# Up-projection, seven-product block path: where partial products are held and added into the gate bank

A Trainium2 kernel in Tile, reviewed for correctness before it was run.

## The reference

~~~python
import math
import jax
import jax.numpy as jnp
from jax import lax
import numpy as np
D_MODEL = 1024
BATCH = 1
SEQ = 512
DEPTH = 1
HEAD_DIM = 64
NSA_HEADS = 8
NSA_KV_GROUPS = 2
NSA_GROUP = NSA_HEADS // NSA_KV_GROUPS
NSA_WIDTH = NSA_HEADS * HEAD_DIM
NSA_KV_WIDTH = NSA_KV_GROUPS * HEAD_DIM
CMP_BLOCK = 32
CMP_STRIDE = 16
CMP_SPAN = CMP_BLOCK // CMP_STRIDE
CMP_HIDDEN = 256
SLC_BLOCK = 64
SLC_RATIO = SLC_BLOCK // CMP_STRIDE
SLC_TOPK = 16
OVERLAP_W = (1, 2, 2, 2, 1)
WINDOW = 512
WIN_QBLOCK = 128
REL_BUCKETS = 32
REL_MAX_DIST = 128
RWKV_HEADS = 8
RWKV_WIDTH = RWKV_HEADS * HEAD_DIM
LORA_W = 64
LORA_A = 64
LORA_G = 128
GN_EPS = 64e-5
D_FF = 2816
CONV_WIDTH = 3
RMS_EPS = 1e-6
NEG_INF = -1e30
FORCE = 1e9
RWKV_SIZES = (RWKV_WIDTH, RWKV_WIDTH, RWKV_WIDTH, LORA_W, LORA_A, LORA_G)
RWKV_IN_WIDTH = sum(RWKV_SIZES)
RWKV_SPLITS = tuple(np.cumsum(RWKV_SIZES)[:-1].tolist())
IN_SIZES = (NSA_WIDTH, NSA_KV_WIDTH, NSA_KV_WIDTH, NSA_KV_WIDTH, NSA_KV_WIDTH, NSA_KV_WIDTH, NSA_KV_WIDTH,
            NSA_HEADS * 3, RWKV_IN_WIDTH, D_MODEL, D_MODEL)
IN_WIDTH = sum(IN_SIZES)
IN_SPLITS = tuple(np.cumsum(IN_SIZES)[:-1].tolist())
kernel_name = 'hybrid_nsa_rwkv7_convffn'
def rmsnorm(x, g):
    xf = x.astype(jnp.float32)
    y = xf * lax.rsqrt(jnp.mean(xf * xf, axis=-1, keepdims=True) + RMS_EPS)
    return (y * g.astype(jnp.float32)).astype(x.dtype)
def t5_bucket(dist):
    n = jnp.maximum(dist, 0)
    max_exact = REL_BUCKETS // 2
    ratio = jnp.log(jnp.maximum(n, 1).astype(jnp.float32) / max_exact) / math.log(REL_MAX_DIST / max_exact)
    large = jnp.minimum(max_exact + (ratio * (REL_BUCKETS - max_exact)).astype(jnp.int32), REL_BUCKETS - 1)
    return jnp.where(n < max_exact, n, large)
def masked_softmax(s, mask, axis):
    s = jnp.where(mask, s.astype(jnp.float32), NEG_INF)
    e = jnp.exp(s - jnp.max(s, axis=axis, keepdims=True)) * mask
    return e / jnp.maximum(jnp.sum(e, axis=axis, keepdims=True), 1e-30)
def compress_blocks(kv, pe, w1, w2):
    b, s, g, dh = kv.shape
    chunks = kv.reshape(b, s // CMP_STRIDE, CMP_STRIDE, g, dh)
    n_cmp = s // CMP_STRIDE - CMP_SPAN + 1
    blocks = jnp.concatenate([chunks[:, i:i + n_cmp] for i in range(CMP_SPAN)], axis=2)
    blocks = blocks + pe[None, None, :, None, :]
    flat = blocks.transpose(0, 1, 3, 2, 4).reshape(b, n_cmp, g, CMP_BLOCK * dh)
    return jax.nn.gelu(flat @ w1) @ w2
def nsa_mixer(q, k_c, v_c, k_s, v_s, k_w, v_w, gate, rel_bias, q_norm_g, k_norm_g,
              cmp_pe_k, cmp_w1_k, cmp_w2_k, cmp_pe_v, cmp_w1_v, cmp_w2_v):
    b, s, _ = q.shape
    G, R, dh = NSA_KV_GROUPS, NSA_GROUP, HEAD_DIM
    q = rmsnorm(q.reshape(b, s, G, R, dh), q_norm_g) * (dh ** -0.5)
    k_c, v_c, k_s, v_s, k_w, v_w = [t.reshape(b, s, G, dh) for t in (k_c, v_c, k_s, v_s, k_w, v_w)]
    t_pos = jnp.arange(s)
    bias_tab = rel_bias.reshape(REL_BUCKETS, G, R)
    kc = rmsnorm(compress_blocks(k_c, cmp_pe_k, cmp_w1_k, cmp_w2_k), k_norm_g)
    vc = compress_blocks(v_c, cmp_pe_v, cmp_w1_v, cmp_w2_v)
    n_cmp = kc.shape[1]
    blk_end = jnp.arange(n_cmp) * CMP_STRIDE + CMP_BLOCK - 1
    dist_c = t_pos[:, None] - blk_end[None, :]
    bias_c = bias_tab[t5_bucket(dist_c)].transpose(2, 3, 0, 1)
    s_c = jnp.einsum('bsgrd,bcgd->bgrsc', q, kc).astype(jnp.float32) + bias_c
    p_c = masked_softmax(s_c, dist_c >= 0, axis=-1)
    o_cmp = jnp.einsum('bgrsc,bcgd->bsgrd', p_c, vc)
    n_slc = s // SLC_BLOCK
    imp_c = jnp.sum(p_c, axis=2)
    imp_pad = jnp.pad(imp_c, ((0, 0), (0, 0), (0, 0), (CMP_SPAN - 1, CMP_SPAN)))
    imp = OVERLAP_W[0] * imp_pad[..., 0:SLC_RATIO * n_slc:SLC_RATIO]
    for o in range(1, SLC_RATIO + CMP_SPAN - 1):
        imp = imp + OVERLAP_W[o] * imp_pad[..., o:o + SLC_RATIO * n_slc:SLC_RATIO]
    blk = jnp.arange(n_slc)[None, :]
    cur = (t_pos // SLC_BLOCK)[:, None]
    forced = (blk == 0) | (blk == cur) | (blk == cur - 1)
    score = jnp.where(forced, FORCE, jnp.where(blk <= cur, imp, -FORCE))
    n_sel = min(SLC_TOPK, n_slc)
    _, idx = lax.top_k(score, n_sel)
    sel_valid = idx <= cur
    nq = s // SLC_BLOCK
    k_blocks = rmsnorm(k_s, k_norm_g).reshape(b, n_slc, SLC_BLOCK, G, dh).transpose(0, 3, 1, 2, 4)
    v_blocks = v_s.reshape(b, n_slc, SLC_BLOCK, G, dh).transpose(0, 3, 1, 2, 4)
    gather = jax.vmap(jax.vmap(lambda blocks, ix: blocks[ix]))
    gi = jnp.arange(G).reshape(1, G, 1, 1, 1, 1)
    ri = jnp.arange(R).reshape(1, 1, R, 1, 1, 1)
    def slc_block(args):
        q_b, idx_b, val_b, t_b = args
        k_sel = gather(k_blocks, idx_b)
        v_sel = gather(v_blocks, idx_b)
        kpos = idx_b[..., None] * SLC_BLOCK + jnp.arange(SLC_BLOCK)
        dist = t_b[:, None, None] - kpos
        mask = (val_b[..., None] & (dist >= 0))[:, :, None]
        bias = bias_tab[t5_bucket(dist)[:, :, None], gi, ri]
        sc = jnp.einsum('bcgrd,bgcnld->bgrcnl', q_b, k_sel).astype(jnp.float32) + bias
        p = masked_softmax(sc, mask, axis=(-2, -1))
        return jnp.einsum('bgrcnl,bgcnld->bcgrd', p, v_sel)
    q_ch = jnp.moveaxis(q.reshape(b, nq, SLC_BLOCK, G, R, dh), 1, 0)
    idx_ch = jnp.moveaxis(idx.reshape(b, G, nq, SLC_BLOCK, n_sel), 2, 0)
    val_ch = jnp.moveaxis(sel_valid.reshape(b, G, nq, SLC_BLOCK, n_sel), 2, 0)
    t_ch = t_pos.reshape(nq, SLC_BLOCK)
    o_slc = jnp.moveaxis(lax.map(slc_block, (q_ch, idx_ch, val_ch, t_ch)), 0, 1).reshape(b, s, G, R, dh)
    nw = s // WIN_QBLOCK
    k_pad = jnp.pad(rmsnorm(k_w, k_norm_g), ((0, 0), (WINDOW, 0), (0, 0), (0, 0)))
    v_pad = jnp.pad(v_w, ((0, 0), (WINDOW, 0), (0, 0), (0, 0)))
    def win_block(args):
        q_b, i = args
        start = i * WIN_QBLOCK
        kw = lax.dynamic_slice_in_dim(k_pad, start, WIN_QBLOCK + WINDOW, axis=1)
        vw = lax.dynamic_slice_in_dim(v_pad, start, WIN_QBLOCK + WINDOW, axis=1)
        t_b = start + jnp.arange(WIN_QBLOCK)
        s_b = start - WINDOW + jnp.arange(WIN_QBLOCK + WINDOW)
        dist = t_b[:, None] - s_b[None, :]
        mask = (dist >= 0) & (dist < WINDOW) & (s_b[None, :] >= 0)
        bias = bias_tab[t5_bucket(dist)].transpose(2, 3, 0, 1)
        sc = jnp.einsum('bqgrd,bkgd->bgrqk', q_b, kw).astype(jnp.float32) + bias
        p = masked_softmax(sc, mask, axis=-1)
        return jnp.einsum('bgrqk,bkgd->bqgrd', p, vw)
    q_wch = jnp.moveaxis(q.reshape(b, nw, WIN_QBLOCK, G, R, dh), 1, 0)
    o_win = jnp.moveaxis(lax.map(win_block, (q_wch, jnp.arange(nw))), 0, 1).reshape(b, s, G, R, dh)
    gt = jax.nn.sigmoid(gate.reshape(b, s, G, R, 3).astype(jnp.float32))
    o = gt[..., 0:1] * o_cmp + gt[..., 1:2] * o_slc + gt[..., 2:3] * o_win
    return o.reshape(b, s, NSA_WIDTH)
def rwkv7_mixer(p_in, mu, w0, w2, a0, a2, g2, k_k, k_a, r_k, ln_g, ln_b):
    b, s, _ = p_in.shape
    H, N = RWKV_HEADS, HEAD_DIM
    shifted = jnp.pad(p_in, ((0, 0), (1, 0), (0, 0)))[:, :-1]
    xl = p_in + (shifted - p_in) * mu
    r, k, v, xw, xa, xg = jnp.split(xl, RWKV_SPLITS, axis=-1)
    w = -jax.nn.softplus(-(w0 + jnp.tanh(xw) @ w2)) - 0.5
    decay = jnp.exp(-jnp.exp(w.astype(jnp.float32)))
    a = jax.nn.sigmoid(a0 + xa @ a2)
    g = jax.nn.sigmoid(xg) @ g2
    heads = lambda t: t.reshape(b, s, H, N).astype(jnp.float32)
    r, k, v, a, decay = heads(r), heads(k), heads(v), heads(a), heads(decay)
    kk = k * k_k.reshape(H, N).astype(jnp.float32)
    kk = kk / jnp.maximum(jnp.sqrt(jnp.sum(kk * kk, axis=-1, keepdims=True)), 1e-12)
    k = k * (1.0 + (a - 1.0) * k_a.reshape(H, N).astype(jnp.float32))
    xs = tuple(jnp.moveaxis(t, 1, 0) for t in (r, decay, k, v, -kk, kk * a))
    def step(state, inp):
        r_t, w_t, k_t, v_t, a_t, b_t = inp
        sa = jnp.einsum('bhij,bhj->bhi', state, a_t)
        state = state * w_t[:, :, None, :] + sa[..., None] * b_t[:, :, None, :] + v_t[..., None] * k_t[:, :, None, :]
        return state, jnp.einsum('bhij,bhj->bhi', state, r_t)
    state0 = jnp.zeros((b, H, N, N), jnp.float32)
    _, y = lax.scan(step, state0, xs)
    y = jnp.moveaxis(y, 0, 1)
    mean = jnp.mean(y, axis=-1, keepdims=True)
    var = jnp.mean(jnp.square(y - mean), axis=-1, keepdims=True)
    y = (y - mean) * lax.rsqrt(var + GN_EPS) * ln_g.reshape(H, N) + ln_b.reshape(H, N)
    y = y + jnp.sum(r * k * r_k, axis=-1, keepdims=True) * v
    return y.reshape(b, s, RWKV_WIDTH) * g
def conv_ffn(h, w_up, conv_w, conv_b, w_down):
    u = h @ w_up
    s = u.shape[1]
    up = jnp.pad(u, ((0, 0), (CONV_WIDTH - 1, 0), (0, 0)))
    c = conv_b + conv_w[0] * up[:, 0:s]
    for j in range(1, CONV_WIDTH):
        c = c + conv_w[j] * up[:, j:j + s]
    val, gate = jnp.split(c, 2, axis=-1)
    return (jax.nn.silu(gate) * val) @ w_down
def setup_inputs(seed: int = 0) -> dict:
    key = jax.random.key(seed)
    ks = iter(jax.random.split(key, 40))
    L, D = DEPTH, D_MODEL
    def nrm(shape, scale):
        return scale * jax.random.normal(next(ks), shape, jnp.float32)
    def unif(shape, lo, hi):
        return jax.random.uniform(next(ks), shape, jnp.float32, lo, hi)
    return {
        'x': nrm((BATCH, SEQ, D), 1.0),
        'attn_norm_g': 1.0 + nrm((L, D), 0.1),
        'w_in': nrm((L, D, IN_WIDTH), D ** -0.5),
        'rel_bias': nrm((REL_BUCKETS, NSA_HEADS), 0.5),
        'q_norm_g': 1.0 + nrm((L, HEAD_DIM), 0.1),
        'k_norm_g': 1.0 + nrm((L, HEAD_DIM), 0.1),
        'cmp_pe_k': nrm((L, CMP_BLOCK, HEAD_DIM), 0.1),
        'cmp_w1_k': nrm((L, CMP_BLOCK * HEAD_DIM, CMP_HIDDEN), (CMP_BLOCK * HEAD_DIM) ** -0.5),
        'cmp_w2_k': nrm((L, CMP_HIDDEN, HEAD_DIM), CMP_HIDDEN ** -0.5),
        'cmp_pe_v': nrm((L, CMP_BLOCK, HEAD_DIM), 0.1),
        'cmp_w1_v': nrm((L, CMP_BLOCK * HEAD_DIM, CMP_HIDDEN), (CMP_BLOCK * HEAD_DIM) ** -0.5),
        'cmp_w2_v': nrm((L, CMP_HIDDEN, HEAD_DIM), CMP_HIDDEN ** -0.5),
        'rwkv_mu': unif((L, RWKV_IN_WIDTH), 0.0, 1.0),
        'rwkv_w0': unif((L, RWKV_WIDTH), -6.0, -1.0),
        'rwkv_w2': nrm((L, LORA_W, RWKV_WIDTH), 0.5 * LORA_W ** -0.5),
        'rwkv_a0': nrm((L, RWKV_WIDTH), 0.1),
        'rwkv_a2': nrm((L, LORA_A, RWKV_WIDTH), 0.5 * LORA_A ** -0.5),
        'rwkv_g2': nrm((L, LORA_G, RWKV_WIDTH), LORA_G ** -0.5),
        'rwkv_k_k': 0.85 + nrm((L, RWKV_WIDTH), 0.05),
        'rwkv_k_a': 1.0 + nrm((L, RWKV_WIDTH), 0.05),
        'rwkv_r_k': nrm((L, RWKV_HEADS, HEAD_DIM), 0.1),
        'rwkv_ln_g': 1.0 + nrm((L, RWKV_WIDTH), 0.1),
        'rwkv_ln_b': nrm((L, RWKV_WIDTH), 0.01),
        'w_proj_a': nrm((L, NSA_WIDTH, D), NSA_WIDTH ** -0.5),
        'w_proj_b': nrm((L, RWKV_WIDTH, D), RWKV_WIDTH ** -0.5),
        'w_out': nrm((L, D, D), D ** -0.5),
        'ffn_norm_g': 1.0 + nrm((L, D), 0.1),
        'w_up': nrm((L, D, 2 * D_FF), D ** -0.5),
        'conv_w': nrm((L, CONV_WIDTH, 2 * D_FF), CONV_WIDTH ** -0.5),
        'conv_b': nrm((L, 2 * D_FF), 0.01),
        'w_down': nrm((L, D_FF, D), D_FF ** -0.5),
    }
def reference(x, attn_norm_g, w_in, rel_bias, q_norm_g, k_norm_g, cmp_pe_k, cmp_w1_k, cmp_w2_k,
              cmp_pe_v, cmp_w1_v, cmp_w2_v, rwkv_mu, rwkv_w0, rwkv_w2, rwkv_a0, rwkv_a2, rwkv_g2,
              rwkv_k_k, rwkv_k_a, rwkv_r_k, rwkv_ln_g, rwkv_ln_b, w_proj_a, w_proj_b, w_out,
              ffn_norm_g, w_up, conv_w, conv_b, w_down):
    for l in range(DEPTH):
        h = rmsnorm(x, attn_norm_g[l])
        proj = h @ w_in[l]
        q, k_c, v_c, k_s, v_s, k_w, v_w, nsa_gate, rwkv_in, gate_a, gate_b = jnp.split(proj, IN_SPLITS, axis=-1)
        o_a = nsa_mixer(q, k_c, v_c, k_s, v_s, k_w, v_w, nsa_gate, rel_bias, q_norm_g[l], k_norm_g[l],
                        cmp_pe_k[l], cmp_w1_k[l], cmp_w2_k[l], cmp_pe_v[l], cmp_w1_v[l], cmp_w2_v[l])
        o_b = rwkv7_mixer(rwkv_in, rwkv_mu[l], rwkv_w0[l], rwkv_w2[l], rwkv_a0[l], rwkv_a2[l], rwkv_g2[l],
                          rwkv_k_k[l], rwkv_k_a[l], rwkv_r_k[l], rwkv_ln_g[l], rwkv_ln_b[l])
        merged = jax.nn.sigmoid(gate_a) * (o_a @ w_proj_a[l]) + jax.nn.sigmoid(gate_b) * (o_b @ w_proj_b[l])
        x = x + (merged @ w_out[l]).astype(x.dtype)
        h2 = rmsnorm(x, ffn_norm_g[l])
        x = x + conv_ffn(h2, w_up[l], conv_w[l], conv_b[l], w_down[l]).astype(x.dtype)
    return x
_drawn_inputs = setup_inputs
def setup_inputs(seed=0):
    import zlib
    import numpy as np
    out = dict(_drawn_inputs(seed))
    spreads = {}
    factors = {'q_norm_g': 6.843,
     'k_norm_g': 6.13,
     'cmp_pe_k': 8.0,
     'cmp_pe_v': 2.992,
     'rwkv_w2': 7.876,
     'rwkv_a0': 4.49,
     'rwkv_k_k': 31.966,
     'rwkv_k_a': 3.553,
     'rwkv_ln_b': 8.0,
     'conv_b': 7.97,
     'rel_bias': 2.797}
    for name, (base, spread) in spreads.items():
        noise = np.random.default_rng([zlib.crc32(name.encode()), seed]).standard_normal(out[name].shape)
        drawn = base * np.exp(spread * noise) if base else spread * noise
        out[name] = jnp.asarray(drawn.astype(out[name].dtype))
    for name, factor in factors.items():
        out[name] = (out[name] * factor).astype(out[name].dtype)
    return out
~~~

## The kernel before

This version gave wrong values:

~~~text
output 0 (1, 512, 1024): relative error 2.365e-01 (under 2e-2 is asked for); farthest at (0, 275, 962): -0.9695724248886108 for 1.5702133178710938
~~~

Parts that the change does not touch are left out, as marked.

~~~python
import functools
import itertools
import math
from contextlib import ExitStack
import numpy as np
import concourse.bass as bass
import concourse.tile as tile
from concourse import mybir
from concourse._compat import with_exitstack
F32 = mybir.dt.float32
F32R = mybir.dt.float32r
I32 = mybir.dt.int32
AF = mybir.ActivationFunctionType
ALU = mybir.AluOpType
AX = mybir.AxisListType
PSUM = bass.MemoryType.PSUM
DRAM = bass.MemoryType.DRAM
S = 512
D = 1024
NT = S // 128
KT = D // 128
DH = 64
H = 8
NH2 = H // 2
C = 64
NCH = S // C
DFF = 2816
NF = DFF // 128
NFH = NF // 2
NCMP = 31
NEG = -1e30
NGA = 1
NGB = 7
DECAY = math.exp(-0.5)
O_Q, O_KC, O_VC, O_KS, O_VS, O_KW, O_VW, O_GATE, O_RWKV, O_GA, O_GB = (
    0, 512, 640, 768, 896, 1024, 1152, 1280, 1304, 3096, 4120)
W_SW = O_RWKV - O_KS
ROWS = {}
# ... lines 39 to 44 left out
NROWS = _n
NR0 = ROWS["ffn_norm_g"][0]
DBG = {}
# ... lines 48 to 69 left out
def hybrid_block(ctx: ExitStack, tc: tile.TileContext, A: dict, out: bass.AP):
    nc = tc.nc
    v, sc, te = nc.vector, nc.scalar, nc.tensor
    NWARM = 15
# ... lines 74 to 78 left out
    cp = ctx.enter_context(tc.tile_pool(name="const", bufs=1))
    ps = ctx.enter_context(tc.tile_pool(name="psum", bufs=1, space=PSUM))
    hp = ctx.enter_context(tc.tile_pool(name="hT", bufs=1))
    dp = ctx.enter_context(tc.tile_pool(name="dram", bufs=1, space=DRAM))
    wp = ctx.enter_context(tc.tile_pool(name="w", bufs=1))
    def pool(name, side="left"):
        cm = tc.tile_pool(name=name, bufs=1, side=side)
# ... lines 86 to 88 left out
    def bank(tag, bufs, shape=(128, 512)):
        return ps.tile(list(shape), F32, name="ps_" + tag, tag=tag, bufs=bufs)
# ... lines 91 to 111 left out
    kc = cp.tile([128, 416], F32, name="kc")
    ident, mask, ones, cmask = kc[:, 0:128], kc[:, 128:256], kc[:, 256:384], kc[:, 384:416]
    prm = cp.tile([128, NROWS], F32, name="prm")
    cw = cp.tile([128, 4, 2 * NF], F32, name="cw")
    xp_cm, xp = pool("x")
    xt = xp.tile([128, NT, D], F32, name="xt")
    eps1 = xp.tile([128, 1], F32, name="eps1")
    v.memset(eps1, 1e-6)
    one = xp.tile([128, 1], F32, name="one")
    v.memset(one, 1.0)
    warm = xp.tile([128, 128], F32, name="warm")
    v.memset(warm, 1.0)
    act(one, one, AF.Sqrt)
    pr0 = xp.tile([8, 128], F32, name="pr0")
# ... lines 126 to 130 left out
    pra = xp.tile([NR0, 128], F32, name="pra")
# ... lines 132 to 137 left out
    ang = cp.tile([128, 8], F32, name="ang")
# ... lines 139 to 144 left out
    def rstd(ap, n, eps=1e-6, tag=""):
        p, w = ap.shape
        m, y = (cp.tile([128, 32], F32, name=k, tag=k + tag, bufs=2)[0:p, 0:w] for k in ("rs_m", "rs_y"))
# ... lines 148 to 168 left out
    def norm_tiles(pool_):
        return (cp.tile([128, NT, 2], F32, name="ss", tag="ss"),
                [pool_.tile([128, D], F32, name="h", tag="h", bufs=NT) for _ in range(NT)])
    hh = hp.tile([128, KT, S], F32R, name="hh", tag="hh")
    hl = hp.tile([128, KT, S], F32R, name="hl", tag="hl")
    order = [f for i in range(NFH) for f in (i, NFH + i)]
    QUARTERED = (5, 7, 9, 11, 13, 15, 17)
    def weight_tiles():
# ... lines 177 to 221 left out
    def wload():
# ... lines 223 to 226 left out
        else:
# ... lines 228 to 230 left out
            else:
                raw = wp.tile([128, kt, n], F32, name="raw", tag=f"raw{next(slots) % 3}", bufs=1)
# ... lines 233 to 246 left out
    def wsplit_():
        if loads:
# ... lines 249 to 260 left out
            else:
                hi = wp.tile([128, kt, n], F32R, name="whi", tag="whi", bufs=2)
# ... lines 263 to 266 left out
                lo = wp.tile([128, kt, n], F32R, name="wlo", tag="wlo", bufs=2)
            low = eng.tensor_tensor(lo, raw, hi.bitcast(F32), op=ALU.subtract)
            if behind:
                tc.add_manual_dep(low.ins, behind.pop().ins.name, mybir.DependencyInfo(
# ... lines 271 to 280 left out
    ssx = xp.tile([128, NT], F32, name="ssx")
# ... lines 282 to 285 left out
    def rstd1(r):
        m, y, z = (xp.tile([128, 1], F32, name=k, tag=k, bufs=2) for k in ("rx_m", "rx_y", "rx_z"))
# ... lines 288 to 292 left out
    omm = cp.tile([128, 14], F32, name="omm")
    w0h, kah, a0h, oma = (cp.tile([128, 4], F32, name=k) for k in ("w0h", "kah", "a0h", "oma"))
    with tc.manual_schedule(engines={getattr(mybir.EngineType, e) for e in ("PE", "Activation", "DVE", "Pool")}):
# ... lines 296 to 298 left out
        hi = wp.tile([128, KT, 128], F32R, name="whi", tag="whi", bufs=2)
        lo = wp.tile([128, KT, 128], F32R, name="wlo", tag="wlo", bufs=2)
# ... lines 301 to 369 left out
    AR = mp.tile([128, NH2, NCH, 2, C], F32, name="AR", tag="AR")
    AB = abp.tile([128, NCH, NH2, 2, 128], F32, name="AB")
    BKT = rp.tile([128, NCH, NH2, 2, DH], F32, name="BKT")
    UV = rp.tile([128, NCH, NH2, 2, DH], F32, name="UV")
    BO = gp.tile([128, 4, S], F32, name="BO", tag="BO")
    PC = rp.tile([128, NH2, NCH], F32, name="PC")
    sg = gp.tile([128, S], F32, name="sg", tag="sg")
    g2 = gp.tile([128, 512], F32, name="g2", tag="g2")
    scanm = tp.tile([128, NCH, C], F32, name="scanm")
    v.memset(scanm, 1.0)
    v.memset(scanm[:, :, 0:1], 0.0)
    wa = tp.tile([128, 512], F32, name="wa")
# ... lines 382 to 388 left out
    def t2(name, bufs=1):
        return tp.tile([128, S], F32, name=name, tag=name, bufs=bufs)
# ... lines 391 to 396 left out
    prb = tp.tile([NROWS - NR0, 128], F32, name="prb")
# ... lines 398 to 408 left out
    cr = tp.tile([88, 2, 128], F32, name="cr")
# ... lines 410 to 424 left out
    qg8 = cp.tile([128, 1], F32, name="qg8")
    L = {}
    def front(p):
# ... lines 428 to 442 left out
        ep = tp.tile([128, NCH, C + 1], F32, name="ep", tag="ep", bufs=2)
# ... lines 444 to 479 left out
    def vectors(p):
# ... lines 481 to 485 left out
        bh = tp.tile([128, NCH, 3, C], F32, name="bh", tag="bh")
# ... lines 487 to 540 left out
    spare = sgp.tile([128, 2, 1024], F32R, name="spare", tag="sg0")
    sg1 = sgp.tile([128, 4, S], F32, name="sg1", tag="sg1")
    tp_cm, tp = pool("rinv")
    ABq = [AB.rearrange("p c a r t -> p (c a) r t")[:, :, g, :] for g in range(2)]
    inv = tp.tile([128, 2, 32, 32], F32, name="inv", tag="inv")
# ... lines 546 to 553 left out
    for k in range(31):
        m, n = 31 - k, k + 1
        tm = tp.tile([128, 256], F32, name="Tm", tag="Tm")
# ... lines 557 to 604 left out
    QK = m2.tile([128, 4096], F32, name="QK", tag="QK")
# ... lines 606 to 608 left out
    vt = m2.tile([128, NT, 2, 128], F32, name="vt")
    gts = m2.tile([128, NT, 24], F32, name="gts")
    qss = m2.tile([128, NT, 8], F32, name="qss")
    kss = m2.tile([128, 2, NT, 2], F32, name="kss")
    KC = m2.tile([128, 2, 2, 32], F32R, name="KC")
# ... lines 614 to 633 left out
    vd = dp.tile([8, 16 * 385], F32, name="vd")
# ... lines 635 to 658 left out
    sg0 = sgp.tile([128, 4, S], F32, name="sg0", tag="sg0")
# ... lines 660 to 715 left out
    def compress():
# ... lines 717 to 731 left out
        kcs = cp.tile([32, 2], F32, name="kcs")
# ... lines 733 to 783 left out
    def group_norm(c0, Ys):
        n1 = tp.tile([128, H], F32, name="n1", tag="n1", bufs=2)
# ... lines 786 to 789 left out
        sq = tp.tile([128, H, DH], F32, name="sq", tag="o", bufs=2)
# ... lines 791 to 798 left out
        o = tp.tile([128, NH2, 128], F32, name="o", tag="o", bufs=2)
# ... lines 800 to 826 left out
    BT = ABf[:, 0:H * S].rearrange("p (h n) -> p h n", h=H)
    tb = [ABf[:, S * (H + m):S * (H + m) + S] for m in range(KT)]
    BC = cp.tile([128, 2, 2, 2, 56], F32, name="BC")
# ... lines 830 to 848 left out
    with tc.manual_schedule(engines={mybir.EngineType.PE, mybir.EngineType.SP}):
        M0 = Ys = gn = None
        X = pb()
        x_own(0, X)
        next(fill, None)
        for c in range(NCH):
            Y = pa()
# ... lines 856 to 862 left out
            Xs = tp.tile([128, NH2, DH], F32, name="Xs", tag="Xs", bufs=2)
            v.tensor_copy(Xs, X[:, 0:256].rearrange("p (a d) -> p a d", d=DH))
            next(fill, None)
            U = pb()
            if c < NCH - 1:
                X = pb()
# ... lines 869 to 876 left out
            if c < NCH - 1:
# ... lines 878 to 881 left out
                M1 = tp.tile([128, NH2, DH], F32, name="M", tag="M", bufs=2)
# ... lines 883 to 893 left out
            if c % 2 == 0:
                Ys = tp.tile([128, H, DH], F32, name="Ys", tag="Ys", bufs=2)
# ... lines 896 to 916 left out
    qst = qk.tile([128, H, S], F32R, name="qst")
    KH = qk.tile([128, 2, 2, S], F32R, name="KH")
    KL = qk.tile([128, 2, 2, S], F32R, name="KL")
# ... lines 920 to 939 left out
    def after(inst, other):
        tc.add_manual_dep(inst.ins, other.ins.name, mybir.DependencyInfo(
# ... lines 942 to 948 left out
    KTS = {mybir.EngineType.PE}
    with tc.manual_schedule(engines=KTS):
        obT = mp.tile([128, 2, NH2, S], F32R, name="obT", tag="AR")
# ... lines 952 to 969 left out
    sC2 = gp.tile([128, 512], F32, name="sC2", tag="sg").rearrange("p (a h n) -> p a h n", a=2, n=32)
    at_cm, at = pool("att")
    Vr = at.tile([128, 4, 2, 128], F32, name="Vr")
    sq = gp.tile([128, 384], F32, name="sq", tag="g2")
# ... lines 974 to 1006 left out
    oaT = m2.tile([128, 2, NH2, S], F32R, name="oaT", tag="QK")
    ev = [0]
    Ps, PTk, maxima = {}, {}, []
    PTs = hp.tile([128, 8, S], F32, name="PTs", tag="hh")
    Pb = [at.tile([128, 4 * S], F32, name="P0"), gp.tile([128, 4 * S], F32, name="P1", tag="BO")]
    P23 = hp.tile([128, 2, 4 * S], F32, name="P23", tag="hl")
    Pb += [P23[:, 0], P23[:, 1]]
    def evac(pt):
        PT = PTs[:, ev[0] % 8]
# ... lines 1016 to 1021 left out
    def compressed(qt):
# ... lines 1023 to 1028 left out
        mx = at.tile([128, H], F32, name="mx", tag="mx", bufs=2)
# ... lines 1030 to 1054 left out
    def scores(u, n, mid=()):
        qt, g, bs = u
        qs = slice(128 * qt, 128 * qt + 128)
        N = 128 * (qt + 1)
        R = 4 * len(bs)
        P = Pb[units.index(u) % 4][:, 0:R * N].rearrange("p (r n) -> p r n", n=N)
        nm = at.tile([128, 8], F32, name="nm", tag="nm", bufs=2)
        sm = at.tile([128, 8], F32, name="sm", tag="sm", bufs=2)
# ... lines 1063 to 1084 left out
    def scale(u):
        qt, g, bs = u
        P, sm = Ps[u]
        R = 4 * len(bs)
# ... lines 1089 to 1101 left out
    def quarter_values(u):
        qt, g, bs = u
        N = 128 * (qt + 1)
# ... lines 1105 to 1107 left out
        T = quarters[u].rearrange("p (b a r n) -> p b r a n", b=2, a=2, n=N)
# ... lines 1109 to 1128 left out
    def turns(u):
        qt, g, bs = u
        P, _ = Ps.pop(u)
# ... lines 1132 to 1139 left out
    def values(u):
        qt, g, bs = u
        qs = slice(128 * qt, 128 * qt + 128)
        O = Ob[:, 256 * g:256 * g + 256]
        PT = PTk.pop(u)
# ... lines 1145 to 1175 left out
            if i < 8:
                mid = [lambda: None, functools.partial(scale, units[i + 1])]
                if i == 0:
                    mid.insert(1, functools.partial(compressed_t, 3))
                scores(units[i + 2], nfill[i], mid)
            elif i == 8:
                scores(units[10], nfill[i], [lambda: None, functools.partial(scale, units[9])])
                scale(units[10])
            elif i == 9:
                scores(units[11], nfill[i], [functools.partial(quarter_turns, units[10], (0, 1))])
                scale(units[11])
                quarter_turns(units[11], (0, 1))
            else:
                filler(nfill[i])
            if i in (1, 5, 7):
                run(compressed({1: 2, 5: 1, 7: 0}[i]))
            if u in quarters:
                quarter_values(u)
            else:
                values(u)
        filler(100)
    dbg("oaT", oaT.bitcast(F32))
    close(at_cm)
    close(qk_cm)
    me_cm, me = pool("merge")
    mpad = me.tile([128, 48], F32, name="mpad")
    v.memset(mpad, 0.0)
    mTl = me.tile([128, KT, S], F32R, name="mTl")
    mTh = mp.tile([128, KT, S], F32R, name="mTh", tag="AR")
    for m in range(KT):
        cs = slice(128 * m, 128 * m + 128)
        pA = dense_fm(oaT[:, 0], oaT[:, 1], 4)
        ta = me.tile([128, S], F32, name="ta", tag="ta", bufs=2)
        stt(ta, siga[m], 1.0, pA, ALU.add, ALU.mult)
        tt(ta, ta, tb[m], ALU.add)
        act(mTh[:, m], ta)
        tt(mTl[:, m], ta, mTh[:, m].bitcast(F32), ALU.subtract)
    close(ab_cm)
    close(gp_cm)
    h2_cm, h2p = pool("h2", "right")
    hh = h2p.tile([128, KT, S], F32R, name="hh2")
    hl = h2p.tile([128, KT, S], F32R, name="hl2")
    hpad = h2p.tile([128, 32], F32, name="hpad")
    v.memset(hpad, 0.0)
    xr_cm, xr = pool("x1", "right")
    x1 = xr.tile([128, NT, D], F32, name="x1")
    sc.dma_start(x1, x_in.rearrange("(t p) d -> p t d", p=128))
    nt_cm, ntp = pool("nt")
    ss, hs = norm_tiles(ntp)
    Wh = hp.tile([128, KT, 512], F32R, name="Wh", tag="hh")
    Wl = hp.tile([128, KT, 512], F32R, name="Wl", tag="hl")
    x1d = dp.tile([2, 128, NT, 512], F32, name="x1d")
    ssr = ntp.tile([128, NT], F32, name="ssr")
    gn2 = cols("ffn_norm_g")
    def add(t, hf, bank_):
        cs = slice(512 * hf, 512 * hf + 512)
        tt(x1[:, t, cs], x1[:, t, cs], bank_, ALU.add)
        square_sums(ss, hs[t], x1, t, hf)
        if hf:
            for half in range(2):
                nc.sync.dma_start(x1d[half, :, t], x1[:, t, 512 * half:512 * half + 512])
    def norm2(pair):
        t = 2 * pair
        r = ssr[:, t:t + 2]
        tt(r, ss[:, t:t + 2, 0], ss[:, t:t + 2, 1], ALU.add)
        rstd(r, D)
        act(hs[t], x1[:, t], AF.Copy, scale=r[:, 0:1])
        ts(hs[t + 1], x1[:, t + 1], r[:, 1:2], None)
    bo = dense_tok(512, mTh, mTl)
    for t in range(NT):
        add(t, 0, bo[t])
    for i in range(KT // 2):
        raw = loads.pop(0)[0]
        act(Wh[:, 2 * i:2 * i + 2], raw)
        tt(Wl[:, 2 * i:2 * i + 2], raw, Wh[:, 2 * i:2 * i + 2].bitcast(F32), ALU.subtract)
        wload()
    wsplit()
    wload()
    wsplit()
    with tc.manual_schedule(engines=KTS):
        for t in range(NT):
            qs = slice(128 * t, 128 * t + 128)
            p = mmb()
            for w in (Wh, Wl):
                for k in range(KT):
                    mm(p, mTh[:, k, qs], w[:, k], w is Wh and k == 0, w is Wl and k == KT - 1)
                    if w is Wh:
                        mm(p, mTl[:, k, qs], w[:, k], False, False)
            add(t, 1, p)
            if t == 1:
                norm2(0)
            if t == 2:
                pair_transposes(gn2, hh, hl, hs, 0)
        norm2(1)
        lead = [mmb(), mmb()]
        tiles = [ahead.pop(0) for _ in range(2)]
        for pair in range(2):
            cs = slice(256 * pair, 256 * pair + 256)
            if pair:
                pair_transposes(gn2, hh, hl, hs, 1)
            for k in range(KT):
                for (hi, _), p in zip(tiles, lead):
                    mm(p[:, cs], hi[:, k], hh[:, k, cs], pair == 0 and k == 0, False)
                    mm(p[:, cs], hi[:, k], hl[:, k, cs], False, False)
            for (_, lo), p in zip(tiles, lead):
                for k in range(KT):
                    mm(p[:, cs], lo[:, k], hh[:, k, cs], False, pair == 1 and k == KT - 1)
    wload()
    wsplit()
    close(nt_cm)
    close(me_cm)
    close(sg_cm)
    close(m2_cm)
    close(mp_cm)
    close(xr_cm)
    fp_cm, fp = pool("ffn")
    hB = hp.tile([128, 4096], F32, name="hB", tag="hl")
    s4 = hB[:, 0:256 * NFH].rearrange("p (k n) -> p k n", k=NFH)
    tmp = hB[:, 256 * NFH:256 * (NFH + 3)].rearrange("p (k n) -> p k n", k=3)
    split = [fp.tile([128, 2, NFH, 256], F32R, name=f"s{j}", tag=f"s{j}") for j in range(4)]
    right = fp.tile([128, NFH, 512], F32, name="right", tag="right")
    def conv(p, f, i):
        c = cgv[i]
        act(c, p, AF.Identity, scale=cw[:, 2, f:f + 1], bias=cw[:, 3, f:f + 1])
        stt(c[:, 1:], p[:, :-1], cw[:, 1, f:f + 1], c[:, 1:])
        stt(c[:, 2:], p[:, :-2], cw[:, 0, f:f + 1], c[:, 2:])
        return c
    TS = hp.tile([128, 2, 4, 2, 256], F32R, name="TS", tag="hh")
    def sum_parts(j, kh):
        if kh:
            return TS[:, 0, j], TS[:, 1, j]
        return split[j][:, 0, NFH - 2:NFH], split[j][:, 1, NFH - 2:NFH]
    def token_sums():
        for kh in range(2):
            def total(o, K, i):
                ks, ns = slice(4 * K + 2 * kh, 4 * K + 2 * kh + 2), slice(256 * i, 256 * i + 256)
                tt(o, hh[:, ks, ns].bitcast(F32), hl[:, ks, ns].bitcast(F32), ALU.add)
            x, y, z, w = [right[:, i].rearrange("p (k n) -> p k n", k=2) for i in range(3, 7)]
            total(x, 0, 1)
            total(y, 1, 1)
            tt(y, x, y, ALU.add)
            yield
            total(z, 0, 0)
            tt(x, z, x, ALU.subtract)
            tt(z, y, z, ALU.subtract)
            yield
            total(w, 1, 0)
            tt(w, w, z, ALU.subtract)
            for j, o in enumerate((y, z, x, w)):
                hi, lo = sum_parts(j, kh)
                act(hi, o)
                tt(lo, o, hi.bitcast(F32), ALU.subtract)
                if j % 2:
                    yield
    def moving(j, k):
        if j < 0:
            K, i = {-1: (0, 0), -2: (1, 0), -3: (1, 1)}[j]
            ns = slice(256 * i, 256 * i + 256)
            return hh[:, 4 * K + k, ns], hl[:, 4 * K + k, ns]
        hi, lo = sum_parts(j, k // 2)
        return hi[:, k % 2], lo[:, k % 2]
    def halves(hi, lo, x):
        act(hi, x)
        tt(lo, x, hi.bitcast(F32), ALU.subtract)
    def two_quarters():
        return [wp.tile([128, 2, 4, 128], F32R, name=k, tag=k, bufs=2) for k in ("whi", "wlo")]
    def by_quarter(w):
        return w.rearrange("p (q k) n -> p q k n", q=2)
    def first_quarters(top, low):
        b11, b12, b21, b22 = top[:, 0:4], top[:, 4:8], low[:, 0:4], low[:, 4:8]
        hi, lo = two_quarters()
        d = pb().rearrange("p (k n) -> p k n", k=4)
        tt(d, b22, b12, ALU.subtract)
        tt(b12, b12, b11, ALU.subtract)
        halves(hi, lo, by_quarter(top))
        tt(b11, b22, b12, ALU.subtract)
        t3 = [split[j][:, :, NFH - 3].rearrange("p q (k n) -> p q k n", k=2) for j in range(2)]
        halves(*t3, by_quarter(d))
        return b11, low, (hi, lo), t3
    def quartered():
        t2, low, (h0, l0), (h3, l3) = ahead.pop(0)
        b21 = low[:, 0:4]
        G, V, W = mmb(), mmb(), pa()[:, 0:256]
        U = hB[:, 256 * (NFH + 3):256 * (NFH + 5)]
        def product(o, hi, lo, j, start=False):
            his, los = ([w[:, k] if len(w.shape) == 3 else w[:, k // 2, k % 2] for k in range(4)] for w in (hi, lo))
            for k in range(4):
                mh, ml = moving(j, k)
                if start and k == 0:
                    te.matmul(o, lhsT=his[k], rhs=mh, start=True, stop=False, skip_group_check=True)
                else:
                    mm_on(o, his[k], mh, False)
                mm_on(o, his[k], ml, False)
            for k in range(4):
                mm_on(o, los[k], moving(j, k)[0], False)
        wload()
        h1, l1 = two_quarters()
        halves(h1[:, 0], l1[:, 0], t2)
        halves(h1[:, 1], l1[:, 1], b21)
        product(W, h0[:, 0], l0[:, 0], -1, True)
        act(G[:, 0:256], W)
        product(V[:, 0:256], h0[:, 1], l0[:, 1], 0, True)
        act(V[:, 256:512], V[:, 0:256])
        h2, l2 = two_quarters()
        tt(b21, b21, t2, ALU.subtract)
        halves(h2, l2, by_quarter(low))
        product(W, h1[:, 0], l1[:, 0], 1)
        act(U[:, 0:256], W)
        product(G[:, 0:256], h1[:, 1], l1[:, 1], -2)
        wsplit()
        product(W, h3, l3, 2)
        act(G[:, 256:512], W)
        act(U[:, 256:512], W)
        product(V[:, 0:256], h2[:, 1], l2[:, 1], 3)
        product(G[:, 256:512], h2[:, 0], l2[:, 0], -3)
        tt(V, V, U, ALU.add)
        return G, V
    def sums(i, lf, rt):
        l0, l1, r0, r1 = lf[:, 0:256], lf[:, 256:512], rt[:, 0:256], rt[:, 256:512]
        s1, s2, s3 = (tmp[:, j] for j in range(3))
        tt(s3, l0, l1, ALU.subtract)
        tt(s1, l1, r1, ALU.add)
        tt(s2, s1, l0, ALU.subtract)
        tt(s4[:, i], r0, s2, ALU.subtract)
        for w, x in zip(split, (l0, s1, s2, s3)):
            act(w[:, 0, i], x)
            tt(w[:, 1, i], x, w[:, 0, i].bitcast(F32), ALU.subtract)
    w_down = A["w_down"][0]
    CH = [(0, 2), (2, 2), (4, 2), (6, 2), (8, 1), (9, 2)]
    def places():
        yield from (0, 1, 2, 3)
        while True:
            yield from (0, 1, 2, 4, 5, 3)
    items, fetch = [], []
    for js, last, froms in (((1, 5, 6), (1, 6, 5), ((1, 0, 0), (5, 0, 1), (6, 1, 1))),
                            ((7, 3), (7, 3), ((7, 0, 1), (3, 1, 1))), ((2, 4), (2, 4), ((2, 1, 0),))):
        for c, n in CH:
            items += [(j, c, n) for j in (last if c + n == NFH else js)]
            at = {q[0]: k for k, q in enumerate(items) if q[1] == c}
            last_of = {1: (1, 5), 5: (5, 6), 6: (0, 6), 7: (7, 7), 3: (3, 7), 2: (2, 4)}
            fetch += [(*f, c, n, tuple(at[q] if q else 0 for q in last_of[f[0]])) for f in froms]
    raws, turns3, turn, place, start, users = {}, itertools.count(), places(), [], [], [(-1, -1)] * 6
    def load_next():
        if not start:
            start.append(next(slots) % 3)
            place.append(next(turn))
        i = place[0]
        if not fetch or len(ready) <= users[i][0] or len(summed) <= users[i][1] or (i > 3 and not T2):
            return False
        j, kh, fh, c, n, users[i] = fetch.pop(0)
        place[0] = next(turn)
        if i < 3:
            raw = wp.tile([128, n, 512], F32, name="raw", tag=f"raw{(start[0] + i) % 3}", bufs=1)
        else:
            o = {3: 2048, 4: 0, 5: 1024}[i]
            raw = hA[:, o:o + 512 * n].rearrange("p (k n) -> p k n", k=n)
        r0 = 128 * (NFH * kh + c)
        nc.sync.dma_start(raw, w_down[r0:r0 + 128 * n, 512 * fh:512 * fh + 512].rearrange("(k p) n -> p k n", p=128))
        raws[j, c] = raw
        return True
    def parts(x, n):
        if next(turns3) % 3 < 2:
            hi = wp.tile([128, n, 512], F32R, name="whi", tag="whi", bufs=2)
            lo = wp.tile([128, n, 512], F32R, name="wlo", tag="wlo", bufs=2)
        else:
            hi, lo = (dn.tile([128, 1024 + p_], F32R, name=k, tag=k)[:, 0:512 * n].rearrange("p (k n) -> p k n", k=n)
                      for k, p_ in (("whi3", 0), ("wlo3", 32)))
        act(hi, x)
        tt(lo, x, hi.bitcast(F32), ALU.subtract)
        return hi, lo
    summed = []
    def difference():
        j, c, n = items[len(summed)]
        x = raws.get((j, c))
        if j == 1 and items[len(summed) + 1][0] == 6 or j == 5 and (5, c) not in T1:
            T1.add((5, c))
            y = raws[5, c]
            tt(y, y, raws[1, c], ALU.subtract)
        if j == 6:
            t = T2[0][:, c:c + n]
            tt(t, x, raws[5, c], ALU.subtract)
            x = t
        elif j == 7:
            tt(x, raws[3, c], x, ALU.subtract)
        elif j == 4:
            t = T2[0][:, c:c + n]
            tt(t, raws[2, c], t, ALU.subtract)
            x = t
        summed.append(x)
    T1 = set()
    turnsb = itertools.count()
    def halves_of(hi, lo, x):
        act(hi, x)
        tt(lo, x, hi.bitcast(F32), ALU.subtract)
        return hi, lo
    def operand(j, c, n):
        if j in (1, 5, 6, 7):
            w = split[(1, 5, 6, 7).index(j)]
            return w[:, 0, c:c + n], w[:, 1, c:c + n]
        if j == 2:
            return split[0][:, 0, c:c + n], split[0][:, 1, c:c + n]
        x = s4[:, c:c + n] if j == 3 else right[:, c:c + n, 256:512]
        i = next(turnsb) % 5
        return halves_of(*(Sb[0][:, i, q, 0:256 * n].rearrange("p (k n) -> p k n", k=n) for q in range(2)), x)
    ready, T2, Sb, X1 = [], [], [], []
    def prepare():
        k = len(ready)
        j, c, n = items[k]
        while len(summed) < min(k + 2, len(items)):
            difference()
        ready.append((parts(summed[k], n), operand(j, c, n)))
    def spare_half(c, n):
        halves_of(split[0][:, 0, c:c + n], split[0][:, 1, c:c + n], right[:, c:c + n, 0:256])
    spent.append(load_next)
    left = None
    tsums, cgv = token_sums(), [*(right[:, i] for i in range(NFH - 3, NFH)), hB[:, 256 * (NFH - 3):256 * (NFH - 1)]]
    for n_, f in enumerate(order):
        if n_ == QUARTERED[-1] + 1:
            hA = hp.tile([128, 4096], F32, name="hA", tag="hh")
            cgv = [hA[:, 512 * i:512 * i + 512] for i in range(4)]
        two = quartered() if n_ in QUARTERED else lead if n_ == 0 else None
        cg = conv(two[0] if two else dense_fm(hh, hl), NF + f, n_ % 2)
        act(cg, cg, AF.Silu)
        cv = conv(two[1] if two else dense_fm(hh, hl), f, 2 + n_ % 2)
        for _ in range(2):
            next(tsums, None)
        if n_ == NF - 1:
            while load_next():
                pass
            prepare()
            while load_next():
                pass
        if n_ % 2 == 0:
            tt(cv, cv, cg, ALU.mult)
            left = cv
        else:
            tt(right[:, f - NFH], cv, cg, ALU.mult)
            sums(f - NFH, left, right[:, f - NFH])
    close(h2_cm)
    dn_cm, dn = pool("down", "right")
    T2.append(dn.tile([128, NFH, 512], F32, name="T2"))
    BX, BY, BZ = [pa(), pa()], [pb(), pb()], [mmb(), mmb()]
    pbank = {1: BX, 2: BX, 5: BY, 3: BY, 6: BZ, 7: BZ, 4: BZ}
    def add_out(t, hf, x, cs=slice(0, 512), queue=None):
        o = X1[0][:, hf, t, cs]
        tt(o, o, x, ALU.add)
        if queue:
            queue.dma_start(out[0][128 * t:128 * t + 128, 512 * hf + cs.start:512 * hf + cs.stop], o)
    def product(k):
        j, c, n = items[k]
        (th, tl), (sh, sl) = ready[k]
        b = pbank[j]
        opens, ends, again = j in (1, 5, 6) and c == 0, c + n == NFH, j in (2, 3, 4, 7)
        tail = k == len(items) - 1
        for i in range(2):
            qs = slice(128 * i, 128 * i + 128)
            pieces = [(b[i], slice(0, 512), opens)]
            if tail and i == 1:
                rest = pb()
                pieces = [(b[i][:, 0:256], slice(0, 256), False), (rest[:, 0:256], slice(256, 512), True)]
            for o, cs, st in pieces:
                go = mm if not again or (tail and cs.start) else lambda o, l, r, start, stop: mm_on(o, l, r, stop)
                for x in range(n):
                    go(o, sh[:, x, qs], th[:, x, cs], st and x == 0, False)
                    go(o, sl[:, x, qs], th[:, x, cs], False, False)
                for x in range(n):
                    go(o, sh[:, x, qs], tl[:, x, cs], False, ends and x == n - 1)
        if not ends:
            return
        if j == 1:
            ev.append(hA[:, 3072:4096].rearrange("p (i n) -> p i n", i=2))
            for i in range(2):
                act(ev[0][:, i], b[i])
        elif j == 6:
            for i in range(2):
                tt(b[i], b[i], ev[0][:, i], ALU.add)
                act(ev[0][:, i], b[i])
            Sb.append(fp.tile([128, 5, 2, 512], F32R, name="Sb", tag="s2"))
        elif j == 5:
            XP = fp.tile([128, 10, 512], F32, name="XP", tag="s1")
            X1.append(XP[:, 0:8].rearrange("p (h t) n -> p h t n", h=2))
            ev.append(XP[:, 8:10])
            for i in range(2):
                act(ev[1][:, i], b[i])
                tt(b[i], b[i], ev[0][:, i], ALU.add)
        elif j == 7:
            for i in range(2):
                add_out(2 + i, 1, b[i], queue=nc.gpsimd)
        elif j == 3:
            for i in range(2):
                add_out(i, 1, b[i], queue=nc.gpsimd)
        elif j == 2:
            for i in range(2):
                add_out(i, 0, b[i], queue=nc.sync)
        else:
            add_out(2, 0, b[0], queue=nc.sync)
            add_out(3, 0, b[1][:, 0:256], slice(0, 256), nc.sync)
            add_out(3, 0, b[1][:, 256:512], slice(256, 512))
            add_out(3, 0, rest[:, 0:256], slice(256, 512), sc)
    ev = []
    AHEAD = 2
    with tc.manual_schedule(engines=KTS | {mybir.EngineType.DVE, mybir.EngineType.Activation}):
        for k in range(len(items)):
            while len(ready) < min(k + 1 + AHEAD, len(items)):
                prepare()
                while load_next():
                    pass
            if k >= 2:
                j, c, n = items[k - 2]
                if j == 1 and c < CH[-1][0]:
                    spare_half(c, n)
                elif j == 3 and c == CH[0][0]:
                    spare_half(*CH[-1])
            product(k)
            if items[k][0] == 3 and items[k][1] == 0:
                for hf in (1, 0):
                    nc.sync.dma_start(X1[0][:, hf], x1d[hf])
# ... lines 1593 to 1597 left out
_INS = ['x', 'attn_norm_g', 'w_in', 'rel_bias', 'q_norm_g', 'k_norm_g', 'cmp_pe_k', 'cmp_w1_k', 'cmp_w2_k',
# ... lines 1599 to 1601 left out
def kernel(**inputs):
# ... lines 1603 to 1609 left out
    for n, a in given.items():
        arrays[f"in_{n}_dram"] = a
        aps[n] = nc.dram_tensor(f"in_{n}_dram", a.shape, mybir.dt.from_np(a.dtype), kind="ExternalInput").ap()
    o = nc.dram_tensor("out_0_dram", (1, S, D), F32, kind="ExternalOutput").ap()
# ... lines 1614 to 1618 left out
~~~

## The change

The quartered up-projection builds the gate and value outputs from seven Winograd products instead of eight. The earlier form copied shared partial sums into PSUM bank `G` and let later matmuls accumulate on them. This version keeps the first partial sum in spare SBUF columns of `hB` and reuses the one already in `U`. It adds both to `G` with VectorE once the matmuls are done, so the result no longer depends on matmuls adding to data written by ScalarE.

~~~diff
--- before.py
+++ after.py
@@ -1372,9 +1372,9 @@
         h1, l1 = two_quarters()
         halves(h1[:, 0], l1[:, 0], t2)
         halves(h1[:, 1], l1[:, 1], b21)
         product(W, h0[:, 0], l0[:, 0], -1, True)
-        act(G[:, 0:256], W)
+        T1_=hB[:, 256*(NFH-1):256*NFH]; act(T1_, W)
         product(V[:, 0:256], h0[:, 1], l0[:, 1], 0, True)
         act(V[:, 256:512], V[:, 0:256])
         h2, l2 = two_quarters()
         tt(b21, b21, t2, ALU.subtract)
@@ -1383,13 +1383,14 @@
         act(U[:, 0:256], W)
         product(G[:, 0:256], h1[:, 1], l1[:, 1], -2)
         wsplit()
         product(W, h3, l3, 2)
-        act(G[:, 256:512], W)
         act(U[:, 256:512], W)
         product(V[:, 0:256], h2[:, 1], l2[:, 1], 3)
         product(G[:, 256:512], h2[:, 0], l2[:, 0], -3)
         tt(V, V, U, ALU.add)
+        tt(G[:, 0:256], G[:, 0:256], T1_, ALU.add)
+        tt(G[:, 256:512], G[:, 256:512], U[:, 256:512], ALU.add)
         return G, V
     def sums(i, lf, rt):
         l0, l1, r0, r1 = lf[:, 0:256], lf[:, 256:512], rt[:, 0:256], rt[:, 256:512]
         s1, s2, s3 = (tmp[:, j] for j in range(3))
~~~

## The check

The check is the build for the chip, then a run in the instruction-level simulator with its race detector on. The run must end, and the outputs must be finite and agree with the reference within bounds. The ways it can end:

A. it passes
B. a data race: two accesses to the same memory (SBUF, PSUM or DRAM) that nothing orders, a PSUM bank conflict among them
C. a semaphore race: a wait that different increments can meet, or an increment or clear that is not ordered with a wait and can change what the wait sees
D. deadlock or hang: instructions wait on each other for ever, whether the build finds the cycle, the simulator stops, or the run times out
E. NaN or inf turns up in an output or on the way
F. wrong values: finite, but they differ from the reference by more than the check allows
G. a read of memory that was never written or still holds another tile's data, or an access out of bounds
H. the build refuses the kernel: no space, an operand or instruction that the hardware rules do not allow, or a check of the builder such as low-precision accumulation
I. the chip stops the program with an error

## The review, before the run

**Algebra.** With b11, b12 in `top` and b21, b22 in `low`, `token_sums` gives S1, S2, S3, S4 for j = 0..3.
- `W` holds P1, then P1+P6, then P1+P6+P7 = U3.
- `G[:, 0:256]` should be P1 + P2. `G[:, 256:512]` should be U3 − P4, the sign coming from `tt(b21, b21, t2, ALU.subtract)`.
- `V` should be P5+P3+U2 and P5+U3.

The two new adds supply the missing P1 and U3. The formulas are therefore right, provided the matmuls leave only P2 and −P4 in `G`.

**Scratch `T1_`.** `hB[:, 256*(NFH-1):256*NFH]` is columns 2560:2816, which is `s4[:, 10]`.
- That row is written only by `sums(10)` at n_ = 21, and the last quartered trip is n_ = 17.
- `cgv[3]` is 2048:2560, `tmp` is 2816:3584 and `U` is 3584:4096, so nothing overlaps.
- Reuse between trips lies within one tile, and Tile orders it.
- `T1_` does not collide with the set `T1`. Safe.

**`U` and `V`.** `act(U[:, 256:512], W)` still captures U3 before its use. `V[:, 0:256]` opens with `start=True`. `V[:, 256:512]` is only a ScalarE copy plus `U`. Safe.

**Operand rules.** Each new add has one PSUM input and one SBUF input, all fp32 and 256 wide. Legal.

**Slots.** `G` is now first written after `V`, so the two swap places in the `mmb` order. Both are consumed by `conv` as before, and no circular wait appears. Tile's dependencies order PE against ScalarE and VectorE on these banks.

**First write of bank `G`: the least trusted place.** Before the change, `act(G[:, 0:256], W)` and `act(G[:, 256:512], W)` defined both halves. Both are gone. The first accesses are now `product(G[:, 0:256], h1[:, 1], l1[:, 1], -2)` and `product(G[:, 256:512], h2[:, 0], l2[:, 0], -3)`.

Neither passes `start=True`, so every matmul goes through `mm_on`. Its body is not shown. Its use for continuing `W`, and for the `again` products of the down-projection, shows that it accumulates.

The Trainium skill's PSUM page says that a matmul without the first flag adds where the written bit is set and overwrites only where it is clear. VectorE and ScalarE writes do not change the bits.

`G` is a rotated bank, not a clean one. Earlier full-width products leave all 512 columns set. Even a bank last used as `V` has columns 0:256 set by its own start matmul. The lower half therefore always adds onto the earlier occupant.

The old failure fits this rule. If `mmb` has three slots, two tiles per n_ make `G` land on the previous trip's `V` bank from n_ = 7 on. There the start matmul cleared columns 256:512 and never set them again. The seed U3 was then overwritten for tokens 256 and up, and the reported worst element is token 275.

In the new order under the same assumption, n_ = 5 gives V slot 1 and G slot 2. Then n_ = 6 uses slots 0 and 1, and n_ = 7 gives V slot 2 and G slot 0. `G` would then sit on a bank last filled by a full 512-column product, so both halves pick up stale pre-activations.

**Size.** Seven of 22 hidden chunk pairs get a gate off by a term about as large as the gate itself. That puts the output error in the tenths, far above 2e-2. The stale data are ordinary finite sums, so NaN is unlikely.

**How it would surface.** If the simulator counts the accumulate's read of the old bytes as a read of another tile's data, it stops there instead. If it cleared the written bits for each new tile, the code would be right. The old error's size and its place in the upper token half speak for bits that persist.

Chances: A 0.10, B 0.02, C 0.01, D 0.02, E 0.02, F 0.63, G 0.17, H 0.02, I 0.01.

Forecast: F.

## The result

The version read memory that it had not written, or went out of bounds.

~~~text
RuntimeError: Attempt to read data for psum tensor ps_mm_5546 (id: 266) accessed memory that's potentially conflicting with
  - ps_mm_5415 (line 90, id: 262)
~~~

## The repair

A later version passed the same check. Against the failing version:

~~~diff
--- before.py
+++ after.py
@@ -1375,19 +1375,19 @@
         product(W, h0[:, 0], l0[:, 0], -1, True)
         T1_=hB[:, 256*(NFH-1):256*NFH]; act(T1_, W)
         product(V[:, 0:256], h0[:, 1], l0[:, 1], 0, True)
         act(V[:, 256:512], V[:, 0:256])
         h2, l2 = two_quarters()
         tt(b21, b21, t2, ALU.subtract)
         halves(h2, l2, by_quarter(low))
         product(W, h1[:, 0], l1[:, 0], 1)
         act(U[:, 0:256], W)
-        product(G[:, 0:256], h1[:, 1], l1[:, 1], -2)
+        product(G[:, 0:256], h1[:, 1], l1[:, 1], -2, True)
         wsplit()
         product(W, h3, l3, 2)
         act(U[:, 256:512], W)
         product(V[:, 0:256], h2[:, 1], l2[:, 1], 3)
         product(G[:, 256:512], h2[:, 0], l2[:, 0], -3)
         tt(V, V, U, ALU.add)
         tt(G[:, 0:256], G[:, 0:256], T1_, ALU.add)
         tt(G[:, 256:512], G[:, 256:512], U[:, 256:512], ALU.add)
         return G, V
~~~

## Why

**The fault.** `G` is taken fresh on every trip by `G, V, W = mmb(), mmb(), pa()[:, 0:256]`. In the old version the first access to each half was a ScalarE copy, `act(G[:, 0:256], W)` for one and `act(G[:, 256:512], W)` for the other. Together they wrote all 512 columns, so each half's bytes belonged to the new tile before a matmul touched that half.

The change deletes both copies and adds the same values later with VectorE. The first access to `G` is now `product(G[:, 0:256], h1[:, 1], l1[:, 1], -2)`.

That call leaves `start` at its default `False`. In `product`, the `te.matmul(..., start=True, ...)` branch is skipped and even the k = 0 matmul goes through `mm_on`. The body of `mm_on` is not shown, but it is what continues `W` and `V`, so it accumulates.

**How the message comes about.** The Trainium skill's PSUM page says that a matmul without the first flag adds where the written bit is set and overwrites where it is clear. The tiles of this tag share rotated banks. Columns 0:256 have their bits set by the earlier uses that the code shows, whether that was a full-width product or a `V` with its own start matmul.

The first matmul into `G` must therefore fetch the old sum. That sum still belongs to the earlier tile in the slot, and nothing of the new tile has been written there. The simulator refuses such a read.

The text fits. Both names, `ps_mm_5546` and `ps_mm_5415`, have the prefix that `bank` gives to one tag, and the "line 90" given for `ps_mm_5415` is the `return ps.tile(...)` in `bank`. The message speaks of an attempt "to read data for psum tensor". The VectorE reads of `G` come only after the matmuls, and `V` opens with `True`, so `G`'s first accumulate is the read that remains.

**The repair.** It is one argument: `product(G[:, 0:256], h1[:, 1], l1[:, 1], -2, True)`. The k = 0 matmul now clears the written bits of the bank and overwrites columns 0:256. The other matmuls of that product add onto data of this tile.

`G` is 512 fp32 wide, which is one 2 KiB bank, and its matmuls have 128 output partitions, which is all four quadrants. The clear therefore covers columns 256:512 as well. `product(G[:, 256:512], h2[:, 0], l2[:, 0], -3)` still has no start flag, yet it finds clear bits and overwrites. The repaired version passes with that line unchanged, so one start serves both halves.

This is a cure and not a silencing of the check. The stale term is no longer added, and the values agree with the reference.

The scratch `T1_`, the reuse of `U[:, 256:512]` and the two VectorE adds stay as they were in the passing version. They have nothing to do with the failure.

**Not settled.** The message names no instruction and no trip. The number of slots behind `mmb` is in lines left out, so which product filled `ps_mm_5415` cannot be counted. What the values would have been had the simulator gone on is not run.

## On a chip

Yes. By the skill's PSUM page the written bits and the old data stay in the bank, so the matmuls without the first flag would add what the bank's earlier tile left into the gate wherever the bit is set, which includes columns 0:256, with no error raised and wrong values in the output. This rests on that page and the code; no chip run is shown.

## The review in hindsight

The review found the place and the mechanism. It said that "Neither passes `start=True`" and that the lower half "always adds onto the earlier occupant". It then forecast F at 0.63 and left G at 0.17.

The step that went wrong is the choice between F and G under "How it would surface." Its last sentence, "The old error's size and its place in the upper token half speak for bits that persist," is a sound argument against bits cleared for each new tile, and so against a pass. It does not favour F over G: persisting bits are also what makes the accumulate a fetch of another tile's bytes.

The old run says nothing against that check. In the old code `act(G[:, 0:256], W)` and `act(G[:, 256:512], W)` wrote each half of `G` before its matmuls, so the earlier run never read foreign bytes there and could end with wrong values. The review noted that these lines "defined both halves", but did not say that the old run had therefore not put the ownership check to the test there.

One question would have decided it: is the accumulate's add a read, and which tile last wrote those columns? The review posed it as "If the simulator counts the accumulate's read of the old bytes" and left it open. A read that the checker refuses comes before any comparison of outputs.

The three-slot count for n_ = 5 to 7 rested on a slot number that is not shown, and the conclusion did not need it.

## What to carry to other kernels

When a write that seeds a PSUM tile is removed, find the new first access to every column. If it is a matmul without the first flag, it adds where the written bit is set, and so reads what the bank's earlier tile left. Check that the first matmul issued into each new tile of a rotated bank has the start flag, and which quadrants its output covers, since the clear reaches those alone; in the passing version one start on 128 partitions cleared the whole bank, so a later product into its other columns could go without. In a simulator that tracks which tile owns the bytes, such an accumulate stops the run before any output is compared.
